# A change to a kernel

A Trainium2 kernel in raw Bass. Each change is traced through the code before it is run; then its result is given, and at the end why.

## The inputs

From the reference program:

~~~python
D_MODEL = 1024
BATCH = 1
SEQ = 256
DEPTH = 2
N_A_LAYERS = DEPTH // 2
N_B_LAYERS = DEPTH - N_A_LAYERS
D_FF = 2816
CONV_WIDTH = 3
N_HEADS = 16
N_KV_GROUPS = 4
HEADS_PER_GROUP = N_HEADS // N_KV_GROUPS
HEAD_DIM = D_MODEL // N_HEADS
N_BRANCH = 3
CMP_BLOCK = 32
CMP_STRIDE = 16
CMP_HIDDEN = 2 * HEAD_DIM
SLC_BLOCK = 64
N_SELECT = 16
WINDOW = 512
Q_BLOCK = 128
N_BUCKETS = 32
MAX_EXACT = N_BUCKETS // 2
MAX_DISTANCE = 4096
EPS = 1e-6
NEG = -1e30
BIG = 1e30
QBLK = 128
NORM_EPS = 1e-6
ROPE_BASE = 10000.0
MAX_POS_OFFSET = 4096
A_HEADS = 8
A_HEAD_DIM = 64
IDX_HEADS = 4
IDX_DIM = 64
DSA_TOPK = 256
A_WIDTH = A_HEADS * A_HEAD_DIM
B_HEADS = 4
B_QK_DIM = 64
B_V_DIM = 128
RET_CHUNK = 128
B_WIDTH = B_HEADS * B_V_DIM
C_HEADS = 4
C_QK_DIM = 64
C_V_DIM = 128
C_WIDTH = C_HEADS * C_V_DIM
D_HEADS = 8
D_NOPE_DIM = 64
D_ROPE_DIM = 32
D_V_DIM = 64
D_Q_LORA = 256
D_KV_LORA = 128
D_WIDTH = D_HEADS * D_V_DIM
EVEN_MIX_WIDTH = A_WIDTH + B_WIDTH
EVEN_IN = sum(EVEN_WIDTHS)
def setup_inputs(seed=0):
    out = dict(first_inputs(seed))
    for name, value in second_inputs(seed + 1).items():
        if name != "x":
            out[name + "_2"] = value
    return out
def setup_inputs(seed=0):
    import zlib
    import numpy as np
    out = dict(_drawn_inputs(seed))
    spreads = {}
    factors = {'ffn2_norm': 3.116,
     'attn_q_norm': 7.746,
     'kv_norm': 5.181,
     'k_norm': 7.448,
     'cmp_pe_k': 4.583,
     'post_norm_2': 3.446,
     'diff_subln_2': 6.727,
     'mla_q_norm_2': 8.0,
     'mla_kv_norm_2': 8.0}
    for name, (base, spread) in spreads.items():
        noise = np.random.default_rng([zlib.crc32(name.encode()), seed]).standard_normal(out[name].shape)
        drawn = base * np.exp(spread * noise) if base else spread * noise
        out[name] = __import__('jax').numpy.asarray(drawn.astype(out[name].dtype))
    for name, factor in factors.items():
        out[name] = (out[name] * factor).astype(out[name].dtype)
    return out
~~~

## The kernel

This version passes the check below. Parts that the changes do not touch are left out, as marked.

~~~python
from contextlib import ExitStack
import numpy as np
import concourse.bass as bass
from concourse import mybir
F32 = mybir.dt.float32
F32R = mybir.dt.float32r
BF16 = mybir.dt.bfloat16
I32 = mybir.dt.int32
ALU = mybir.AluOpType
ACT = mybir.ActivationFunctionType
AX = mybir.AxisListType.X
P = 128
T = 256
# ... lines 14 to 18 left out
ND = 4
# ... lines 20 to 31 left out
C_ID, C_ONE, C_BLK, C_PB, C_PD, C_M, C_DEC, C_FRB, C_FRD, C_PM = (
# ... lines 33 to 74 left out
class Tiles:
    def __init__(self, base, starts):
        self.base, self.starts = base, starts
    def __getitem__(self, key):
        rows, t, cols = key
        return self.base[rows, self.starts[t]:self.starts[t] + T][:, cols]
def build(nc, a, out):
    ctx = ExitStack()
    with ctx:
        def sb(name, shape, dt=F32):
            return ctx.enter_context(nc.sbuf_tensor(name, shape, dt))
        sems = {}
        def S(name):
            if name not in sems:
                sems[name] = ctx.enter_context(nc.semaphore(name))
            return sems[name]
# ... lines 91 to 95 left out
        sqs = sb("sqs", [P, 512])
# ... lines 97 to 106 left out
        gsub, gmq, gmk, gq, gk = par[:, 112:113], par[:, 113:115], par[:, 115:116], par[:, 116:117], par[:, 117:120]
# ... lines 108 to 118 left out
        rt = sb("rt", [P, 512])
        rstd = sb("rstd", [P, 512])
# ... lines 121 to 141 left out
        psum = ctx.enter_context(nc.psum_tensor("psum", [P, 8 * 512], F32))
        bank = [psum[:, 512 * i:512 * (i + 1)] for i in range(8)]
# ... lines 144 to 151 left out
        ident = cst[:, C_ID:C_ID + P]
        blk1 = cst[:, C_BLK:C_BLK + P]
# ... lines 154 to 161 left out
        qT = arena[:, 20:28]
# ... lines 163 to 426 left out
        JOBS = {
            "kv": [fm(0, raw[:, 0:2]), fm(1, raw[:, 2:4]), fm(2, kT[:, 0:2]), nat(3, 0, T, vn[:, 0]),
                   fm(4, kT[:, 2:4]), nat(5, 0, T, vn[:, 1])],
            "q": [fm(0, qT[:, 0:2]), nat(1, 0, 48, gates[:, :, :], ACT.Sigmoid)]
            + [fm(c + 1, qT[:, 2 * c:2 * c + 2]) for c in range(1, 4)],
            "even": [fm(c, bqk[:, 2 * c:2 * c + 2]) for c in range(2)]
            + [fm(2, iq)]
            + [special(3, [("F", 0, lambda w: w[:, 0:P], P), ("F", T, lambda w: w[:, 64:132], 68)],
                       [(ik[64:P], lambda b: b[64:P, 0:T], slice(64, P)),
                        (ik[0:64], lambda b: b[0:64, T:2 * T], slice(0, 64)),
                        (iwT, lambda b: b[64:68, T:2 * T], slice(64, 68))])]
# ... lines 438 to 444 left out
            + [special(1, [("F", 0, lambda w: w[:, 0:P], P)], [(dq[:, 2], lambda b: b[:, 0:T], slice(0, P))])]
            + [special(1, [("F", 0, lambda w: w[:, 64:160], 96)],
                       [(dkr[64:96, :], lambda b: b[64:96, 0:T], slice(64, 96))])]
# ... lines 448 to 465 left out
        def nsa_duos():
            duos = []
            for pair in range(8):
                g, heads = pair // 2, (2 * pair, 2 * pair + 1)
                rows = [slice(0, 64), slice(64, P)]
                q = [qT[r, pair] for r in rows]
                gate = [gates[:, :, 6 * pair + br:6 * pair + br + 4:3].rearrange("p t h -> p h t") for br in range(3)]
                tile = dict(tile=pair, unit=pair, gate=None)
                duos.append(dict(kind="cmp", q=q, k=[kcT[r, g * NC:(g + 1) * NC] for r in rows],
                                 bias=tcmp[:, :].rearrange("p (i n h) -> p h i n", i=2, h=16)[:, 2 * pair:2 * pair + 2],
                                 scale=SQRT_D, v=[vc[:, g * 64:(g + 1) * 64]] * 2, rows=rows, coef=gate[0],
                                 first=True, last=False, **tile))
                for br in range(2):
                    src = [kT if (g % 2) == half else kS for half in range(2)]
                    duos.append(dict(kind="full", q=q, k=[src[i][rows[i], 2 * br + g // 2] for i in range(2)],
                                     bias=t384[:, pair % 2, :, :], scale=SQRT_D,
                                     v=[[vn[:, br, t, g * 64:(g + 1) * 64] for t in range(2)]] * 2, rows=rows,
                                     coef=gate[1 + br], first=False, last=br == 1, **tile))
            return duos
        def even_duos():
            duos = []
            rows = [slice(0, 64), slice(64, P)]
            for pair in range(4):
                duos.append(dict(kind="full", q=[eq[r, pair] for r in rows], k=[ek[r, pair] for r in rows],
                                 bias=dmask[:, None, :].to_broadcast([P, 2, 384]), scale=SQRT_D,
                                 v=[[ev[:, t, h * 64:(h + 1) * 64] for t in range(2)] for h in (2 * pair, 2 * pair + 1)],
                                 rows=rows, coef=None, first=True, last=True, tile=pair, unit=pair, gate=eg[:, pair]))
            return duos
        def odd_duos():
            duos = []
            bias = causal[:, None, :].to_broadcast([P, 2, 384])
            rows = [slice(0, 64), slice(64, P)]
            for h in range(4):
                v = [cv[:, t, h * P:(h + 1) * P] for t in range(2)]
                duos.append(dict(kind="full", q=[cq[r, h] for r in rows], k=[ck[r, h] for r in rows], bias=bias,
                                 scale=SQRT_D, v=[v, v], rows=[slice(0, P)] * 2, coef="lambda", first=True, last=True,
                                 tile=h, unit=h, gate=None))
            for pair in range(4):
                hs = (2 * pair, 2 * pair + 1)
                duos.append(dict(kind="full", q=[q96[0:96, h] for h in hs], k=[k96[0:96, h] for h in hs], bias=bias,
                                 scale=96 ** -0.5, v=[[mv[:, t, h * 64:(h + 1) * 64] for t in range(2)] for h in hs],
                                 rows=rows, coef=None, first=True, last=True, tile=4 + pair, unit=4 + pair,
                                 gate=dg[:, pair]))
            return duos
        STAGES = {"nsa": nsa_duos(), "even": even_duos(), "odd": odd_duos()}
        DBASE, FBASE, UBASE = {}, {}, {}
        m0 = f0 = u0 = 0
        for name, duos in STAGES.items():
            DBASE[name], FBASE[name], UBASE[name] = m0, f0, u0
# ... lines 515 to 519 left out
        TILE_COUNT = {"nsa": {c: c + 1 for c in range(8)}, "even": {0: 9, 1: 10, 2: 11, 3: 12, 4: 13, 5: 13, 6: 14, 7: 14},
                      "odd": {4: 15, 5: 16, 6: 17, 7: 18, 0: 19, 1: 19, 2: 20, 3: 20}}
        @block.tensor
        def _(pe):
            wb = Ring("b")
            n = dict(half=0, rn=0, sq=0, sqn=0, pj=0, ffn=0, hid=0, sa=0, tok=0, copy=0, res=RES)
            mm = nc.tensor.matmul
            pe.sem_inc(wb.free, 2)
            def sum_squares(nacc, w, mat, src=None, dst=None):
                src = sqs[:, :] if src is None else src
                dst = bank[6] if dst is None else dst
                n["sq"] += 1
                pe.wait_ge(S("sq_ready"), n["sq"])
                if dst is bank[6]:
                    pe.wait_ge(S("rt_ready"), n["rn"])
                for t in range(nacc):
# ... lines 536 to 541 stand in the diff
                for j in range(4):
                    n["half"] += 1
                    pe.wait_ge(S("half_ready"), n["half"])
                    m = mm(bank[6][:, 0:T], one1, sqm[:, 2 * j, :], start=j == 0, stop=j == 3)
                m.then_inc(S("ss_ready"), 1)
                n["rn"] += 1
                n["sqn"] += 4
            def sum_pairs():
                pe.wait_ge(S("rt_ready"), n["rn"])
                for j in range(4):
                    pe.wait_ge(S("sqn_ready"), n["sqn"] + j + 1)
                    for t in (2 * j, 2 * j + 1):
                        m = mm(bank[7][:, T:2 * T], one1, sqm[:, t, :], start=t == 0, stop=t == KT - 1)
                m.then_inc(S("ss_ready"), 1)
                n["rn"] += 1
                n["sqn"] += 4
            def turn_rms():
                n["tok"] += 1
                pe.wait_ge(S("rms_ready"), n["tok"])
                for tt in range(2):
                    m = mm(bank[7][:, T - 2 + tt:T - 1 + tt], rln[:, tt * P:(tt + 1) * P], ident[:, 0:1],
                           start=True, stop=True)
                m.then_inc(S("tok_ready"), 1)
            def first_chunk(dsts, cols):
                for k in range(KT):
                    pe.wait_ge(S("gh_ready"), n["hn"] + k + 1)
                    for i, (dst, c) in enumerate(zip(dsts, cols)):
                        wh, wl = c(k)
                        mm(dst, wh, hnh[:, k, :], start=k == 0 and i == 0, stop=False)
                        mm(dst, wl, hnh[:, k, :], start=False, stop=False)
                for k in range(KT):
                    pe.wait_ge(S("hn_ready"), n["hn"] + k + 1)
                    for i, (dst, c) in enumerate(zip(dsts, cols)):
                        m = mm(dst, c(k)[0], hnl[:, k, :], start=False, stop=k == KT - 1 and i == len(dsts) - 1)
                n["hn"] += KT
                return m
            def mm3(dst, wh, wl, xh, xl, start, stop):
                mm(dst, wh, xh, start=start, stop=False)
                mm(dst, wh, xl, start=False, stop=False)
                return mm(dst, wl, xh, start=False, stop=stop)
            def add_rows(i, u, xh, xl, chunks, tiles=None, first=False):
# ... lines 583 to 586 left out
                for o in range(KT):
                    c = slice(o * P, (o + 1) * P)
# ... lines 589 to 593 left out
            def weights(s, g):
                c = slice(g * P, (g + 1) * P)
# ... lines 596 to 602 left out
            def ffn(sums=True, extra=lambda: None, halves=False):
                def up(i, u):
# ... lines 605 to 614 left out
                    for g in range(2):
                        c = slice(g * P, (g + 1) * P)
# ... lines 617 to 640 left out
            def conv():
                def gates_in(i, u):
# ... lines 643 to 650 left out
                    for g, dst in enumerate((bank[b][:, 0:T], bank[b][:, T:2 * T], bank[b + 1][:, 0:T])):
                        if i is FIRST and u == 0 and g < 2:
                            continue
                        if g == 2 and u == 1:
                            pe.wait_ge(S("rt_ready"), n["rn"])
                        if g != 1:
                            pe.wait_ge(S("a_lo"), n["sa"] + 2 * u + g // 2 + 1 + 4 * i)
                        s, c = (n["sa"] + g // 2) % 2, slice(g % 2 * P, g % 2 * P + P)
# ... lines 659 to 675 left out
            def project(name, between=lambda chunk: None):
                jobs = JOBS[name]
                for idx, job in enumerate(jobs):
# ... lines 679 to 695 left out
                    else:
                        for kind, at, cols, m_ in job["parts"]:
                            for k in range(KT):
# ... lines 699 to 702 left out
                                else:
                                    t = slice(m_ * P, (m_ + 1) * P)
# ... lines 705 to 708 left out
                    if idx == 1:
                        turn_rms()
                    if idx == len(jobs) - 1 or jobs[idx + 1]["chunk"] != chunk:
                        between(chunk)
                n["sa"] += len(COLS[name])
            def mix_out(name):
                pe.wait_ge(S("rt_ready"), n["rn"])
                for i, c in enumerate(OUT_ORDER[name]):
                    if c in TILE_COUNT[name]:
                        pe.wait_ge(S("tile_ready"), TILE_COUNT[name][c])
                    add_rows(i // 2, i % 2, hnh[:, c, :], hnl[:, c, :], KT,
                             (row_tile(wbh, wah, i), row_tile(wbl, wal, i)), i == 0)
                n["res"] += RES
                wb.advance(KT)
            def attend(name, between=lambda st: None):
                duos = STAGES[name]
                M, d0, u0_ = len(duos), DBASE[name], UBASE[name]
                for st in range(M + LAG + 1):
                    between(st)
                    if st < M:
                        g, du = d0 + st, duos[st]
                        x0 = 2 * (g % 2)
                        q, k = du["q"], du["k"]
                        if g >= 2:
                            pe.wait_ge(S("max_ready"), g - 1)
                        if du["kind"] == "full":
                            for i in range(2):
                                mm(bank[x0 + i][:, 0:T], q[i][:, P:T], k[i], start=True, stop=True)
                            for i in range(2):
                                x = mm(bank[x0 + i][:, T:384], q[i][:, 0:P], k[i][:, 0:P], start=True, stop=True)
                        else:
                            for t in range(2):
                                for i in range(2):
                                    x = mm(bank[x0 + i][:, t * NC:(t + 1) * NC], q[i][:, t * P:(t + 1) * P], k[i],
                                           start=True, stop=True)
                        x.then_inc(S("s_ready"), 1)
                    if st >= LAG and st - LAG < M:
                        j = st - LAG
                        g, du = d0 + j, duos[j]
# ... lines 748 to 753 left out
                        for i in range(1 if merged else 2):
                            p, b = probs(g)[:, i], bank[6 + i]
                            if du["kind"] == "full":
                                pe.transpose(b[:, 0:P], p[:, T:384], ident)
                                pe.transpose(b[:, P:T], p[:, 0:P], ident)
                                x = pe.transpose(b[:, T:384], p[:, P:T], ident)
                            else:
                                pe.transpose(b[0:NC, 0:P], p[:, 0:NC], ident)
                                x = pe.transpose(b[0:NC, P:T], p[:, NC:2 * NC], ident)
                        x.then_inc(S("pt_ready"), 1)
                    if st >= LAG + 1:
# ... lines 765 to 772 left out
                        rows = du["rows"]
                        if du["kind"] == "cmp":
                            for i in range(2):
                                x = mm(o[rows[i], 0:T], v_[i], pt[i][0:NC, 0:T], start=first, stop=last)
                        elif du["coef"] == "lambda":
                            mm(o[:, 0:T], v_[0][0], pt[0][:, 0:T], start=True, stop=False)
                            x = mm(o[:, P:T], v_[0][1], pt[0][:, T:384], start=False, stop=True)
                        else:
                            for i in range(2):
                                mm(o[rows[i], 0:T], v_[i][0], pt[i][:, 0:T], start=first, stop=False)
                            for i in range(2):
                                x = mm(o[rows[i], P:T], v_[i][1], pt[i][:, T:384], start=False, stop=last)
# ... lines 785 to 789 left out
            for j in range(4):
                for t in range(2):
                    for tt in range(2):
                        x = pe.transpose(bank[j][:, t * T + tt * P:t * T + (tt + 1) * P],
                                         xn[:, tt, (2 * j + t) * P:(2 * j + t + 1) * P], ident)
# ... lines 795 to 797 left out
            mm(bank[7][0:16, 0:EW], rb[:, :], onehot[:, 0:EW], start=True, stop=True).then_inc(S("rows_ready"), 1)
            mm(bank[5][0:16, 0:EW], rb[:, :], onehot[:, EW:2 * EW], start=True, stop=True).then_inc(S("rows_ready"), 1)
# ... lines 800 to 818 left out
            def kv_between(c):
                if c in (3, 5):
                    sum_squares(1, 512, blk1)
            project("kv", kv_between)
            pe.wait_ge(S("cmp_w_loaded"), 32)
            for v in range(2):
                pe.wait_ge(S("blk_ready"), 8 * (v + 1))
                if v == 1:
                    pe.wait_ge(S("rt_ready"), n["rn"])
                for j in range(16):
                    x = mm(bank[7 - v][:, 0:60], w1s[v][:, j, :], blk[:, v, j, :], start=j == 0, stop=j == 15)
                x.then_inc(S("cmp_ready"), 1)
            ffn(sums=False)
            pe.wait_ge(S("hcmp_ready"), 2)
            def q_between(c):
                if c == 0:
                    mm(bank[0][:, 0:60], w2k[:, :], hcmp[:, 0, :], start=True, stop=True)
                    for g in range(4):
# ... lines 837 to 842 stand in the diff
            pe.wait_ge(S("nsa_in"), 1)
# ... lines 844 to 854 stand in the diff
            def index_scores(heads):
                for h in heads:
                    r = slice(64 * (h % 2), 64 * (h % 2) + 64)
                    if h >= 2:
                        pe.wait_ge(S("relu_ready"), h - 1)
                    for tt in range(2):
                        x = mm(bank[h % 2][:, tt * T:(tt + 1) * T], iq[r, h // 2, tt * P:(tt + 1) * P], ik[r, :],
                               start=True, stop=True)
                    x.then_inc(S("idx_ready"), 1)
            def retention_scores(heads):
                for h in heads:
                    r = slice(64 * (h % 2), 64 * (h % 2) + 64)
                    q, k = rot[r, h // 2], rot[r, 2 + h // 2]
# ... lines 868 to 870 left out
                    mm(b[:, 0:T], k[:, 0:P], q, start=True, stop=True)
                    mm(b[:, T:384], k[:, P:T], q[:, P:T], start=True, stop=True).then_inc(S("ret_s"), 1)
            def retention_values(heads):
                for h in heads:
# ... lines 875 to 879 left out
                    mm(o[:, 0:T], bv[:, 0, h * P:(h + 1) * P], p[:, 0:T], start=True, stop=False)
                    mm(o[:, P:T], bv[:, 1, h * P:(h + 1) * P], p[:, T:384], start=False, stop=True
                       ).then_inc(S("ret_o"), 1)
            def even_between(c):
                if c == 2:
                    wait_scaled(pe, PJ["q"] + 2)
                    for j in range(2):
                        x = mm(bank[2 + j][:, :], cst[:, C_PB:C_PB + P],
                               bqk[:, 2 * j:2 * j + 2, :], start=True, stop=True)
                    x.then_inc(S("bswap_ready"), 1)
                elif c == 4:
                    wait_scaled(pe, PJ["q"] + 4)
                    pe.wait_ge(S("rt_ready"), n["rn"])
# ... lines 893 to 902 left out
                elif c == 7:
                    wait_finished(pe, PJ["q"] + 6)
                    pe.wait_ge(S("rt_ready"), n["rn"])
# ... lines 906 to 909 left out
                elif c == 10:
                    pe.wait_ge(S("ret_out"), 4)
                    for j in range(2):
                        x = mm(bank[2 + j][:, :], one1, bqk[:, 2 * j:2 * j + 2, :], start=True, stop=True)
                    x.then_inc(S("gn_sum"), 1)
                elif c in (12, 13):
                    sum_squares(1, 512, one1)
# ... lines 917 to 920 left out
            attend("even")
            mix_out("even")
            sum_residual()
            def odd_between(c):
                if c == 2:
                    sum_squares(2, T, one1)
                elif c == 3:
                    sum_squares(1, T, one1)
                elif c == 4:
                    wait_scaled(pe, PJ["even"] + 3)
                    mm(bank[7][64:96, 0:T], cst[64:96, C_PD + 64:C_PD + 96], dkr[64:96, :], start=True, stop=True
                       ).then_inc(S("dkr_swap"), 1)
                elif c == 5:
                    pe.wait_ge(S("latent_w_loaded"), 32)
                    pe.wait_ge(S("lat_ready"), 1)
                    for h in range(8):
                        for k in range(2):
                            x = mm(bank[h // 2][0:96, h % 2 * T:(h % 2 + 1) * T], uq[:, k, h * 96:(h + 1) * 96],
# ... lines 939 to 941 left out
                elif c == 6:
                    pe.wait_ge(S("rt_ready"), n["rn"])
                    pe.wait_ge(S("dkr_turned"), 1)
                    vcols = ukv.rearrange("p (h c) -> p h c", h=8)[:, :, 64:P]
                    for tt in range(2):
                        x = mm(bank[6 + tt][:, :], dq[:, 2, tt * P:(tt + 1) * P], vcols, start=True, stop=True)
                    x.then_inc(S("mv_mm"), 1)
                elif c == 7:
                    for h in range(8):
                        if h % 2 == 0:
                            pe.wait_ge(S("q96_evac"), h // 2 + 1)
                        x = mm(bank[h // 2][0:64, h % 2 * T:(h % 2 + 1) * T], ukv[:, h * P:h * P + 64],
# ... lines 954 to 956 left out
                elif c == 8:
                    for j in range(4):
                        pe.wait_ge(S("k96_evac"), j + 1)
                        mm(bank[j][0:96, :], cst[0:96, C_PD:C_PD + 96], q96[0:96, 2 * j:2 * j + 2, :],
# ... lines 961 to 963 left out
            def sum_heads(st):
                if st in (9, 10):
                    pe.wait_ge(S("max_ready"), DBASE["odd"] + 7)
# ... lines 967 to 970 left out
            for j in range(4):
                half, tt = j // 2, j % 2
                if Y_BANK[j] == 6:
                    pe.wait_ge(S("rt_ready"), n["rn"])
# ... lines 975 to 987 left out
        def _(act):
# ... lines 989 to 1029 left out
            def squares(srcs, dst=None):
                dst = sqs[:, :] if dst is None else dst
                at = 0
                act.wait_ge(S("ss_ready"), n["rn"])
# ... lines 1034 to 1036 left out
                x.then_inc(S("sq_ready"), 1)
            def take_root(w, inv, dst=None, used=0, src=None):
                dst = rt if dst is None else dst
                src = bank[6] if src is None else src
                act.wait_ge(S("ss_ready"), n["rn"] + 1)
                act.wait_ge(S("rt_used"), n["rn"] - used)
                act.activation(dst[:, 0:w], src[:, 0:w], ACT.Sqrt, bias=eps[:, 0:1], scale=inv
                               ).then_inc(S("rt_ready"), 1)
                n["rn"] += 1
# ... lines 1046 to 1049 left out
            def root_residual(src, wait):
                act.wait_ge(S("ss_ready"), n["rn"])
# ... lines 1052 to 1055 left out
                act.wait_ge(S("ss_ready"), n["rn"] + 1)
                act.wait_ge(S("rt_used"), n["rn"])
                act.activation(rt[:, 0:T], bank[6][:, 0:T], ACT.Sqrt, bias=eps[:, 0:1], scale=1.0 / D
                               ).then_inc(S("rt_ready"), 1)
# ... lines 1060 to 1073 left out
            def deferred_norm(g):
                act.wait_ge(S("ss_ready"), n["rn"])
# ... lines 1076 to 1084 left out
            def root_pairs():
                act.wait_ge(S("ss_ready"), n["rn"] + 1)
                act.wait_ge(S("rt_used"), n["rn"])
                act.activation(rt[:, 0:T], bank[7][:, T:2 * T], ACT.Sqrt, bias=eps[:, 0:1], scale=1.0 / D
                               ).then_inc(S("rt_ready"), 1)
# ... lines 1090 to 1157 left out
            def project(name, between=lambda chunk: None):
                jobs = JOBS[name]
                n["pn"] += 1
                for idx, job in enumerate(jobs):
# ... lines 1162 to 1164 left out
                    if idx == 1:
                        act.wait_ge(S("tok_ready"), n["pn"])
                        link(act.activation(rtok, bank[7][:, T - 2:T], ACT.Copy))
                        act.sem_inc(S("tok_copied"), 1)
# ... lines 1169 to 1195 left out
            def attend(name, behind=lambda st: None):
                duos = STAGES[name]
                M, d0 = len(duos), DBASE[name]
                for st in range(M + LAG + 2):
                    if LAG <= st < M + LAG:
                        g = d0 + st - LAG
                        act.wait_ge(S("pt_ready"), g + 1)
                        if g >= 2:
                            act.wait_ge(S("pv_done"), g - 1)
                        r = slice(2 * (g % 2), 2 * (g % 2) + 2)
                        if duos[st - LAG]["coef"] == "lambda":
                            x = act.activation(ptb[:, 2 * (g % 2), :], bank[6][:, 0:384], ACT.Copy)
                        elif duos[st - LAG]["kind"] == "full":
                            x = act.activation(ptb[:, r, :], two_banks(6, P, 384), ACT.Copy)
                        else:
                            x = act.activation(ptb[0:NC, r, 0:T], two_banks(6, NC, T), ACT.Copy)
                        x.then_inc(S("pt_copied"), 1)
                    if name == "nsa" and st >= LAG + 2 and duos[st - LAG - 2]["last"]:
                        du = duos[st - LAG - 2]
                        act.wait_ge(S("pv_done"), d0 + st - LAG - 1)
                        act.activation(hnh[:, du["tile"], :], bank[4 + du["unit"] % 2][:, 0:T], ACT.Copy
                                       ).then_inc(S("o_hi"), 1)
                    if st < M:
                        g = d0 + st
                        act.wait_ge(S("max_ready"), g + 1)
                        if duos[st]["kind"] == "cmp":
                            p = probs(g)[:, :, 0:2 * NC]
                            x = act.activation(p, p, ACT.Exp)
                        else:
                            for m in range(2):
                                r, p = 2 * (g % ND) + m, probs(g)[:, m]
                                for lo, hi, i in ((0, T, 1), (T, 384, 0)):
                                    x = act.activation(p[:, lo:hi], p[:, lo:hi], ACT.Exp, scale=-1.0,
                                                       bias=nmx[:, r, i:i + 1], accum_out=sm[:, r, i:i + 1])
                        x.then_inc(S("exp_ready"), 1)
                    behind(st)
# ... lines 1232 to 1238 left out
            for half in range(2):
                k = slice(4 * half, 4 * half + 4)
# ... lines 1241 to 1250 left out
            act.sem_inc(S("a_hi"), 1)
# ... lines 1252 to 1255 left out
            act.dma_start(posi[:, :], a["positions_2"].to_broadcast([P, T])).then_inc(S("rest_loaded"), 16)
# ... lines 1257 to 1271 left out
            def kv_between(c):
# ... lines 1273 to 1275 left out
                elif c in (3, 5):
                    take_root(512, 1.0 / 64)
            project("kv", kv_between)
            first_two("ffn")
            act.wait_ge(S("pj_ready"), n["pj"])
            for t in range(KT):
                gained(G_FFN1_1, t)
            for v in range(2):
                act.wait_ge(S("cmp_ready"), v + 1)
                act.activation(hcmp[:, v, :], bank[7 - v][:, 0:60], ACT.Gelu_apprx_tanh).then_inc(S("hcmp_ready"), 1)
            ffn(G_FFN1_1, "q", sums=False)
            deferred_norm(G_MIX_1)
            def q_between(c):
                if c == 0:
                    act.wait_ge(S("kc_ready"), 1)
                    act.activation(vc[:, :], bank[1][0:NC, 0:T], ACT.Copy)
# ... lines 1292 to 1302 stand in the diff
            ffn(G_FFN2_1, "even")
            deferred_norm(G_PRE_0)
            def even_between(c):
                if c == 4:
                    act.wait_ge(S("widx_turned"), 1)
                    act.activation(widx[:, :, :].rearrange("p t h -> p (t h)"), bank[6][:, 0:8], ACT.Copy
                                   ).then_inc(S("widx_ready"), 1)
                if c in (4, 6):
                    for h in (c - 4, c - 3):
                        act.wait_ge(S("idx_ready"), h + 1)
                        if h >= 2:
                            act.wait_ge(S("score_done"), h - 1)
# ... lines 1315 to 1320 left out
                if c in (12, 13):
                    take_root(512, 1.0 / P, (rt, sqs)[c - 12], c - 12)
# ... lines 1323 to 1329 left out
            attend("even")
# ... lines 1331 to 1334 left out
            def odd_between(c):
# ... lines 1336 to 1338 left out
                elif c == 2:
                    take_root(T, 1.0 / 256)
                    squares([(dq[:, 2, :], T)])
                elif c == 3:
                    take_root(T, 1.0 / 128)
# ... lines 1344 to 1362 left out
            def c_norm(st):
                if st in (7, 9):
                    j = (st - 7) // 2
                    act.wait_ge(S("c_out"), j + 1)
                    squares([(cq[:, 2 * j:2 * j + 2, :].rearrange("p t c -> p (t c)"), 512)], (sqs[:, :], rstd[:, :])[j])
                elif st in (10, 11):
                    take_root(512, 1.0 / P, (rt, sqs)[st - 10], st - 10, bank[st - 10])
            attend("odd", c_norm)
# ... lines 1371 to 1378 left out
        def _(v):
            link = Link(v, "dve_link")
            n = dict(rn=0, ffn=0, hid=0, acc=0, sa=0, ra=0, gh=0, sqn=0, pj=0, copy=0)
            v.sem_inc(S("a_free"), 2)
            v.sem_inc(S("hid_ready"), 2)
            v.sem_inc(S("gs_ready"), 2)
            v.sem_inc(S("conv_ready"), 2)
            def inverse_root(w):
                v.wait_ge(S("rt_ready"), n["rn"] + 1)
                link(v.reciprocal(rstd[:, 0:w], rt[:, 0:w]))
                v.sem_inc(S("rt_used"), 1)
                n["rn"] += 1
            def inverse_rms(tokens=False):
                v.wait_ge(S("rt_ready"), n["rn"] + 1)
                link(v.reciprocal(rln, rt[:, 0:T]))
                v.sem_inc(S("rt_used"), 1)
                if tokens:
                    v.sem_inc(S("rms_ready"), 1)
                n["rn"] += 1
            def lo_a(w=T, i=0, u=0):
# ... lines 1399 to 1403 left out
                v.sem_inc(S("a_free"), 1)
# ... lines 1405 to 1446 left out
            def residual(scale, g=None):
# ... lines 1448 to 1454 left out
                v.sem_inc(wb_free, 1)
# ... lines 1456 to 1458 left out
            def post_residual(g, following=None, last=False):
# ... lines 1460 to 1466 left out
                v.sem_inc(wb_free, 1)
# ... lines 1468 to 1485 left out
            def ffn(g, after, sums=True, tasks={}):
# ... lines 1487 to 1489 left out
                def step(i, u, more=True):
                    hs, gs = (n["hid"] + u) % 2, (n["ffn"] + u) % 2
                    v.wait_ge(S("gu_ready"), n["ffn"] + u + 1 + 2 * i)
                    v.tensor_tensor(tmp[:, gs, :].rearrange("p (g c) -> p g c", g=2),
                                    bank[4 + gs][:, :].rearrange("p (g c) -> p g c", g=2),
                                    rln[:, None, :].to_broadcast([P, 2, T]), ALU.mult).then_inc(S("gs_ready"), 1)
# ... lines 1496 to 1526 left out
            def conv(after):
                r2 = rstd[:, 0:T]
                link(v.memset(tmp[:, 0, 0:2], 0.0))
                def first_lows(half):
# ... lines 1531 to 1534 left out
                    if half:
                        x.then_inc(S("a_lo"), 1)
                        v.wait_ge(S("a_lo"), n["sa"] + 1)
                        v.sem_inc(S("a_free"), 1)
# ... lines 1539 to 1563 left out
                def lo_conv(i, u, j):
# ... lines 1565 to 1570 left out
                    v.sem_inc(S("a_free"), 1)
# ... lines 1572 to 1588 left out
            def attend(name, between=lambda st: None, behind=lambda st: None):
# ... lines 1590 to 1592 left out
                for st in range(M + back):
                    between(st)
                    if st < M:
                        g, du = d0 + st, duos[st]
                        x0, r = 2 * (g % 2), slice(2 * (g % ND), 2 * (g % ND) + 2)
                        v.wait_ge(S("s_ready"), g + 1)
# ... lines 1599 to 1618 left out
                    if 1 <= st <= M:
# ... lines 1620 to 1626 left out
                        if du["coef"] is None:
                            v.reciprocal(rs[:, r, :], sm[:, r, :]).then_inc(S("rs_ready"), 1)
# ... lines 1629 to 1652 left out
                    if st >= back and duos[st - back]["last"]:
# ... lines 1654 to 1668 left out
                        if name == "nsa":
                            v.wait_ge(S("o_evac"), u0_ + du["unit"] + 1)
                            v.sem_inc(S("tile_ready"), 1)
# ... lines 1672 to 1674 left out
                        elif tile % 2:
                            v.wait_ge(S("o_evac"), u0_ + du["unit"] + 1)
                            v.sem_inc(S("c_out"), 1)
# ... lines 1678 to 1693 left out
            for half in range(2):
# ... lines 1695 to 1699 left out
                k = slice(4 * half, 4 * half + 4)
# ... lines 1701 to 1704 left out
            v.sem_inc(S("a_lo"), 1)
            v.sem_inc(S("a_free"), 1)
            n["sqn"] += 4
            lo_first("ffn", 1)
            def copy_parameters():
# ... lines 1710 to 1712 left out
                v.sem_inc(S("par_ready"), 1)
            def reduce_angle(ang, col):
# ... lines 1715 to 1722 left out
                v.sem_inc(S("ang_ready"), 1)
# ... lines 1724 to 1741 left out
            def kv_between(c):
                if c in (3, 5):
# ... lines 1744 to 1746 left out
                    link(v.scalar_tensor_tensor(kk, kk, gk[:, 1 + r:2 + r], rstd[:, :], ALU.mult, ALU.mult))
            project("kv", kv_between)
            v.sem_inc(S("kT_ready"), 1)
# ... lines 1750 to 1753 left out
            lo_first("q", 1)
            def normed_queries(j):
                inverse_root(512)
                qq = qT[:, 2 * j:2 * j + 2, :].rearrange("p t c -> p (t c)")
                link(v.scalar_tensor_tensor(qq, qq, gq[:, 0:1], rstd[:, :], ALU.mult, ALU.mult))
            def q_between(c):
                if c == 1:
                    inverse_root(60)
                    link(v.scalar_tensor_tensor(kcT[:, :], kcT[:, :], gk[:, 0:1], rstd[:, 0:60], ALU.mult, ALU.mult))
                elif c in (2, 3):
                    normed_queries(c - 2)
# ... lines 1765 to 1782 stand in the diff
            attend("nsa", late_queries)
            mix_rest("nsa")
            lo_first("ffn", 0)
            residual(1.0, G_FFN2_1)
            lo_first("ffn", 1)
            ffn(G_FFN2_1, "even")
            residual(0.5, G_PRE_0)
            lo_first("even", 1)
            def rotate(i):
                link(v.tensor_tensor(rot[:, i, :], bank[2 + i // 2][:, i % 2 * T:(i % 2 + 1) * T], rope[:, 1, :],
                                     ALU.mult))
                link(v.tensor_tensor(tmp[:, 0, 0:T], bqk[:, i, :], rope[:, 0, :], ALU.mult))
                return link(v.tensor_tensor(rot[:, i, :], rot[:, i, :], tmp[:, 0, 0:T], ALU.add))
            def index_sums(heads):
                for h in heads:
# ... lines 1798 to 1805 left out
                    v.sem_inc(S("score_done"), 1)
# ... lines 1807 to 1812 left out
            def group_root(j):
                v.wait_ge(S("rt_ready"), n["rn"] + 1)
                link(v.reciprocal(rstd[:, 0:512], (rt, sqs)[j][:, 0:512]))
                v.sem_inc(S("rt_used"), 1)
                n["rn"] += 1
            def group_norm(j):
                r2 = bqk[:, 2 * j:2 * j + 2, :].rearrange("p t c -> p (t c)")
                g2 = bg[:, 2 * j:2 * j + 2, :].rearrange("p t c -> p (t c)")
                link(v.tensor_tensor(r2, r2, rstd[:, :], ALU.mult))
# ... lines 1822 to 1836 left out
            def even_between(c):
# ... lines 1838 to 1842 left out
                elif c == 3:
                    rotate(2)
                    rotate(3)
                    v.sem_inc(S("rot_ready"), 1)
# ... lines 1847 to 1859 left out
                elif c == 10:
                    v.wait_ge(S("gn_sum"), 1)
                    for j in range(2):
                        r2 = bqk[:, 2 * j:2 * j + 2, :].rearrange("p t c -> p (t c)")
                        link(v.scalar_tensor_tensor(r2, bank[2 + j][:, :], -1.0 / P, r2, ALU.mult, ALU.add))
                        v.sem_inc(S("gn_centered"), 1)
# ... lines 1866 to 1871 left out
            v.sem_inc(S("dsa_in"), 1)
            attend("even", behind=lambda st: group_root(0) if st == len(STAGES["even"]) else None)
# ... lines 1874 to 1884 left out
            r = slice(64, 96)
# ... lines 1886 to 1893 left out
            def odd_between(c):
                if c == 0:
# ... lines 1896 to 1899 left out
                    v.sem_inc(S("lam_in"), 1)
# ... lines 1901 to 1910 left out
                elif c == 4:
                    v.wait_ge(S("dkr_swap"), 1)
                    link(v.tensor_tensor(tmp[r, 0, 0:T], bank[7][r, 0:T], rope[r, 3, :], ALU.mult))
                    v.sem_inc(S("dkr_turned"), 1)
# ... lines 1915 to 1931 left out
            v.sem_inc(S("odd_in"), 1)
            def c_norm(j):
                v.wait_ge(S("rt_ready"), n["rn"] + (1, 2)[j == 0])
                link(v.reciprocal(rstd[:, 0:512], (rt, sqs)[j][:, 0:512]))
                v.sem_inc(S("rt_used"), 1)
# ... lines 1937 to 1952 left out
        def _(g):
            g.sem_inc(S("b_lo"), 2)
# ... lines 1955 to 1967 left out
            def rows(chunks_):
# ... lines 1969 to 1976 left out
            g.dma_start(lamp[:, :, :], a["diff_lambda_2"].to_broadcast([P, 4, 64])).then_inc(S("lamp_loaded"), 16)
            after_first_a("ffn")
            for c in range(FC):
# ... lines 1980 to 1982 left out
                if c % 2 and c < 16:
                    q = slice(8 * (c - 1), 8 * (c + 1))
                    g.dma_start(fscr[q].rearrange("q h m -> h q m"),
                                frow[0:16, None, 0:BW].to_broadcast([16, 16, BW])).then_inc(S("bias_stored"), 16)
# ... lines 1987 to 2012 left out
            def attend(name):
                for st, du in enumerate(STAGES[name]):
                    g_ = DBASE[name] + st
                    g.wait_ge(S("rs_ready"), g_ + 1)
                    if du["kind"] == "cmp" or du["coef"] == "lambda":
                        continue
                    for i in range(2):
                        r, p = 2 * (g_ % ND) + i, probs(g_)[:, i, 0:T]
                        x = g.tensor_scalar(p, p, rs[:, r, 1:2], None, ALU.mult)
                    x.then_inc(S("p1_scaled"), 1)
# ... lines 2023 to 2056 left out
~~~

## The check

Each version is built for the chip and then run in the instruction-level simulator with its race detector on. The run must end, and the outputs must be finite and agree with the reference within bounds. A version can fail by a data race, a semaphore race, a deadlock, NaN or inf, wrong values, a read of memory that it has not written, or a refusal by the build. The simulator fills memory that was never written with NaN and refuses most reads of bytes that still belong to an earlier tile.

## Change 1, to the kernel above

~~~diff
--- before.py
+++ after.py
@@ -536,6 +536,23 @@
                     m = mm(dst[:, 0:w], mat, src[:, t * w:(t + 1) * w], start=t == 0, stop=t == nacc - 1)
                 m.then_inc(S("ss_ready"), 1)
                 n["rn"] += 1
+            def sum_heads_compact():
+                n["sq"] += 1
+                pe.wait_ge(S("sq_ready"), n["sq"])
+                pe.wait_ge(S("rt_ready"), n["rn"])
+                for r in range(4):
+                    m = mm(bank[6][32 * r:32 * r + 32, 0:P], blk1[:, 48:80], sqs[:, r * P:(r + 1) * P],
+                           start=True, stop=True)
+                m.then_inc(S("ss_ready"), 1)
+                n["rn"] += 1
+            def spread_late(j):
+                pe.wait_ge(S("late_inv"), j + 1)
+                if j >= 1:
+                    pe.wait_ge(S("late_queries"), j)
+                for r in range(4):
+                    rows = slice(32 * r, 32 * r + 32)
+                    m = mm(bank[r][:, 384:512], rstd[rows, T:384], rstd[rows, j * P:(j + 1) * P], start=True, stop=True)
+                m.then_inc(S("late_spread"), 1)
             n["hn"] = 0
             def sum_residual():
                 pe.wait_ge(S("rt_ready"), n["rn"])
@@ -837,6 +854,8 @@
                         x = mm(bank[1][0:NC, g * 64:(g + 1) * 64], hcmp[:, 1, g * NC:(g + 1) * NC], w2v[:, :],
                                start=True, stop=True)
                     x.then_inc(S("kc_ready"), 1)
+                elif c == 4:
+                    sum_heads_compact()
                 else:
                     sum_squares(1, 60 if c == 1 else 512, blk1)
             project("q", q_between)
@@ -844,11 +863,13 @@
             pe.wait_ge(S("swap_kT"), 32)
             def nsa_between(st):
                 if st == 1:
-                    sum_squares(1, 512, blk1)
+                    sum_heads_compact()
                 elif st == 3:
                     pe.wait_ge(S("rt_ready"), n["rn"])
-                elif st in (12, 15, 18, 21):
-                    pe.wait_ge(S("late_queries"), st // 3 - 3)
+                elif st in (6, 11):
+                    spread_late(st // 6)
+                elif st in (12, 18):
+                    pe.wait_ge(S("late_queries"), st // 6 - 1)
             attend("nsa", nsa_between)
             mix_out("nsa")
             ffn()
@@ -1292,11 +1313,11 @@
                     link(act.activation(kcT[:, :], bank[0][:, 0:60], ACT.Copy))
                     squares([(kcT[:, :], 60)])
                 else:
-                    take_root(60 if c == 1 else 512, 1.0 / 64)
+                    take_root({1: 60, 4: P}.get(c, 512), 1.0 / 64)
                     wait_scaled(act, PJ["kv"] + (1 if c == 1 else c + 1))
                     squares(pair(qT, c - 1))
             project("q", q_between)
-            take_root(512, 1.0 / 64, sqs, 1)
+            take_root(P, 1.0 / 64, sqs, 1)
             attend("nsa", lambda st: hi_row(st - 14) if st in (14, 15) else None)
             mix_rest("ffn")
             deferred_norm(G_FFN2_1)
@@ -1765,18 +1786,24 @@
             project("q", q_between)
             wait_finished(v, PJ["q"])
             def late_queries(st):
-                if st in (6, 9, 12, 15):
-                    j, t = 2 + (st - 6) // 6, (st // 3) % 2
-                    if t == 0:
-                        v.wait_ge(S("rt_ready"), n["rn"] + 1)
-                    link(v.reciprocal(rstd[:, 0:T], (rt if j == 2 else sqs)[:, t * T:(t + 1) * T]))
-                    x = v.scalar_tensor_tensor(qT[:, 2 * j + t, :], qT[:, 2 * j + t, :], gq[:, 0:1], rstd[:, 0:T],
-                                               ALU.mult, ALU.mult)
-                    link(x)
+                if st == 2:
+                    link(v.reduce_sum(rstd[:, 384:386], ident[:, 0:P:16].rearrange("p (r h) -> p h r", h=2), AX))
+                    link(v.tensor_copy(rstd[:, T:384].rearrange("p (h c) -> p h c", h=2),
+                                       rstd[:, 384:386, None].to_broadcast([P, 2, 64])))
+                elif st in (3, 5):
+                    j = st // 4
+                    v.wait_ge(S("rt_ready"), n["rn"] + 1)
+                    link(v.reciprocal(rstd[:, j * P:(j + 1) * P], (rt, sqs)[j][:, 0:P]))
+                    v.sem_inc(S("late_inv"), 1)
+                    v.sem_inc(S("rt_used"), 1)
+                    n["rn"] += 1
+                elif st in (8, 13):
+                    j = st // 8 + st // 13
+                    v.wait_ge(S("late_spread"), j)
+                    qq = qT[:, 2 + 2 * j:4 + 2 * j, :].rearrange("p t (h c) -> p (t h) c", h=2)
+                    spread = psum.rearrange("p (b c) -> p b c", c=512)[:, 0:4, 384:512]
+                    link(v.scalar_tensor_tensor(qq, qq, gq[:, 0:1], spread, ALU.mult, ALU.mult))
                     v.sem_inc(S("late_queries"), 1)
-                    if t == 1:
-                        v.sem_inc(S("rt_used"), 1)
-                        n["rn"] += 1
             gc = gates[:, 0, 0:48:3]
             link(v.tensor_scalar(gc, gc, cst[:, C_PM:C_PM + 1], None, ALU.mult))
             v.sem_inc(S("nsa_in"), 1)
~~~

### Trace

1. Hunks in the diff's order.
- PE gains `sum_heads_compact` (bank 6 columns 0:128, `sqs`, `blk1[:, 48:80]`, semaphores sq_ready, rt_ready, ss_ready).
- PE gains `spread_late(j)` (banks 0 to 3 columns 384:512, `rstd`, semaphores late_inv, late_queries, late_spread).
- `q_between` on PE uses the compact sum at c == 4.
- `nsa_between` uses it at st 1, spreads at st 6 and 11, and waits on late_queries at st 12 and 18.
- ACT takes roots of width 128 for the last two query pairs (`rt`, then `sqs`).
- DVE `late_queries` builds a selector at st 2, inverts at st 3 and 5, and scales `qT` at st 8 and 13 from PSUM.

2. Is the compact sum right? `blk1[:, 48:80]` is read as columns 48..79 of the head-block ones matrix: 16 columns of head 0, then 16 of head 1. The product with `sqs[:, r*P:(r+1)*P]` lands at partitions 32r..32r+31. Quadrant r then holds head 0 in rows 0-15 and head 1 in rows 16-31, for token columns r*128 of the flattened (t c) pair. The four outputs start at 0, 32, 64, 96. The PSUM page of the Trainium skill makes the zero region the written quadrants of the bank, so the four `start=True` groups do not clear one another. All 128 rows of columns 0:128 are written before ACT reads them.

3. Do the counts of roots agree? PE sums at c = 1 (60 wide), 2, 3, 4 and st 1. ACT roots at c = 1, 2, 3, 4 have widths 60, 512, 512, 128, and one more of 128 follows into `sqs`. DVE consumes c = 1, then `normed_queries(0)` and `(1)`, then j = 3//4 = 0 from `rt` and j = 5//4 = 1 from `sqs`. Five against five against five. Overwriting `sqs[:, 0:128]` follows the ss_ready that ends PE's read of it.

4. Is the selector right? `ident[:, 0:P:16]` has eight columns, with ones at rows 0, 16, ..., 112. Viewed as (r h) and summed over r, h = 0 gives ones at rows 0, 32, 64, 96 and h = 1 at 16, 48, 80, 112. The copy widens this to `rstd[:, 256:384]`, 64 columns per h. Then `rstd[rows, T:384]` transposed, times `rstd[rows, j*P:(j+1)*P]`, gives row p the inverse from row 32r + 16h(p). The value is right on every partition. Inverses occupy 0:128 and 128:256, clear of the selector. The copy and the reciprocal are linked before `v.sem_inc(S("late_inv"), 1)`.

5. Is the final product legal and well indexed? At st 8, j = 1 + 0 = 1 gives tiles 4:6. At st 13, j = 1 + 1 = 2 gives tiles 6:8. `qq` is [128, 4, 128] with index (t h), matching r. `spread` is [128, 4, 128], the only PSUM input, alongside an SBUF `qq`; the Trainium skill's PSUM page allows one PSUM tensor input to VectorE. Pairs 4 and 5 start at st 12 after late_queries >= 1; pairs 6 and 7 at st 18 after >= 2.

6. Can it deadlock? PE st 6 needs late_inv 1, from DVE st 3. DVE st 8 needs late_spread 1, from PE st 6. PE st 11 needs late_inv 2 (DVE st 5) and late_queries 1 (DVE st 8). DVE st 13 needs late_spread 2 from PE st 11. Reaching DVE between(13) needs scores only through g = 12. Each wait points backwards in stage number, and no cycle appears.

7. Are the bytes at columns 384:512 free? Full scores write 0:256 and 256:384 of `bank[x0 + i]`; cmp scores write less. The second spread overwrites the first only after `pe.wait_ge(S("late_queries"), j)`. So no byte is shared between scores and spread.

8. Are the banks free? Scores of duo g are in banks 2*(g%2) and the next. PE at st 5 passes `pe.wait_ge(S("max_ready"), g - 1)` with g = 5, which proves max_ready >= 4: duos 0 to 3 have been read. Duo 4 sits in banks 0 and 1, duo 5 in banks 2 and 3. The second half of the stage deals with j = st - LAG, and lines 748-753 are left out. At st 6 `between(st)` runs before that stage's max_ready wait, and `spread_late(0)` waits only on late_inv >= 1, which DVE gives at its own st 3, before it has read duos 3, 4 and 5. Hence PE may write banks 0 to 3 at columns 384:512 while DVE reads scores of duo 4 or 5 from the same banks and all quadrants.

9. Does the other direction have an order? DVE at between(8) has read duos 0 to 7 and then reads all four banks. Its wait `late_spread >= 1` orders it after the spread, not against PE's later score matmuls. PE at st 8 needs max_ready >= 7 and at st 9 needs max_ready >= 8, both already met by DVE's reading of duo 7. So PE's score matmuls of duo 8 into banks 0 and 1, and of duo 9 into banks 2 and 3, are free to run during `scalar_tensor_tensor(qq, qq, ..., spread)`. late_queries is waited on by PE only at st 11 and 12, too late to hold them. At st 11 the printed proof is max_ready >= 9, so duos 9 and 10 may still be under reading while the second spread writes. At DVE st 13 the same overlap recurs with duos 13 and 14.

10. Do disjoint columns excuse this? The Trainium skill's PSUM page states that a TensorE write and a VectorE read in one bank and quadrant collide whether or not the bytes overlap, with disjoint columns measured as colliding. The spread uses all 128 partitions, hence every quadrant. No printed semaphore separates these pairs. In the old version the late scaling read `rt` and `sqs` in SBUF, so the hazard is new.

11. A smaller place: the spread's four matmuls use row tiles 0, 32, 64, 96, each into its own bank, so they do not break the row-tile rule among themselves. The `psum.rearrange` form on the tensor itself is described as available, so a build refusal is unlikely.

12. Weighing: values, counts, selector and waits all agree, and bytes are disjoint. What stands is an unordered same-bank access between PE and DVE, in steps 8 and 9, arising on any schedule where nothing else holds PE. The forecast is a PSUM bank conflict, reported as a race. The remaining doubt is whether the detector compares whole banks or only bytes; on bytes alone the version would be expected to pass.

Verdict before the run: it fails with a data race (chance of passing: 42 in 100).

### Result

The version deadlocked.

~~~text
DeadlockException: Deadlock detected!
simulate(): machine quiescent with 39 timeline(s) still parked — deadlock:
  Core 0: DVE waits for PE, PE waits for DVE.
  The program has branches, so an instruction said to be still to come may never run.
  Core 0: DVE is stuck at 
~~~

## Trying a fix

The message says only that DVE and PE wait for each other; the instruction at which DVE is stuck is cut off. `spread_late(st // 6)` passes 6 // 6 = 1 at stage 6 and 11 // 6 = 1 at stage 11, never 0. At stage 6 PE therefore waits for `late_inv` 2, which DVE gives at stage 5, and then for `late_queries` 1. DVE gives that only at stage 8, behind `late_spread` 1, which this very call would raise. PE has not issued the scores of duo 6, so DVE likely stops already at `s_ready` 7. The change's new argument set this off. A repair has to supply 0, then 1, so that the first spread waits only for the first inverse. The other index formulas recount right: 3 // 4 and 5 // 4 give 0, 1; stages 8 and 13 give 1, 2; stages 12 and 18 give 1, 2.

~~~diff
--- before.py
+++ after.py
@@ -868,5 +868,5 @@
                     pe.wait_ge(S("rt_ready"), n["rn"])
                 elif st in (6, 11):
-                    spread_late(st // 6)
+                    spread_late(st // 11)
                 elif st in (12, 18):
                     pe.wait_ge(S("late_queries"), st // 6 - 1)
~~~

6 // 11 = 0 and 11 // 11 = 1, so stage 6 skips the `late_queries` wait and raises `late_spread` 1; DVE passes stage 8, then PE passes stage 11 and DVE stage 13. Both inverse blocks are now used. The risk is what the deadlock hid: the spread and the scores share banks 0 to 3 in disjoint columns, with PE and DVE unordered there. A bank-wide detector would refuse that; a byte-wide one should pass it. Chance of passing: 72 in 100.

The patched version failed with a data race.

~~~text
PsumBankConflict: PSUM bank conflict (core 0): PE WRITE(psum) and the earlier DVE READ(psum) both use PSUM bank 0, partitions 0-31, and nothing orders them: the earlier instruction is DVE instruction #596 and engine PE is only synchronized with DVE instructions through #593. Two engines may not access one 2048-byte PSUM bank within the same 32-partition quadrant at the same time, reads included and whether or not their bytes overlap (here partitions 0-127 on DVE and 0-127 on PE): the bank is one single-ported RAM per partition and the hardware does not arbitrate. On trn2 the NEFF runs to completion and NRT reports TRAINIUM_NC_ERROR_TYPE_PSUM_COLLISION (NRT_EXEC_COMPLETED_WITH_ERR, code 1004), a colliding read can return corrupted data and a colliding Activation or DVE write is mostly dropped; measured for every pairing of a PE write, an Activation read or write and a DVE read or write in one block, clean across quadrants and across banks. Order the two with a semaphore wait, or put them on different banks. (neuron-cc's scheduler fences such pairs, in a pass concourse does not run; Ti
~~~

### A second try, on top of the first

The deadlock is gone and the bank hazard of the trace's steps 8 and 9, which it hid, shows. PE writes bank 0 on partitions 0-127 while DVE #596's read is unordered; PE knows DVE only through #593. Printed waits allow both overlaps: PE at stage 6 proves only `max_ready` 4 before spreading, and after `late_spread` nothing holds scores of duos 8 and 9 while DVE reads all four banks at its stage 8. Stages 11 and 13 repeat this. A repair needs both sides: before a spread at stage s, wait for `max_ready` s, so that every issued duo has been read; before the scores of stages 8 and 13, wait for `late_queries` 1 and 2. Those replace the waits at 12 and 18. DVE's own `s_ready` waits order earlier scores before its spread reads. Moving the waits keeps the layout, whereas banks 4 to 7 carry outputs and transposes.

~~~diff
--- before.py
+++ after.py
@@ -868,7 +868,8 @@
                     pe.wait_ge(S("rt_ready"), n["rn"])
                 elif st in (6, 11):
+                    pe.wait_ge(S("max_ready"), st)
                     spread_late(st // 11)
-                elif st in (12, 18):
-                    pe.wait_ge(S("late_queries"), st // 6 - 1)
+                elif st in (8, 13):
+                    pe.wait_ge(S("late_queries"), st // 6)
             attend("nsa", nsa_between)
             mix_out("nsa")
~~~

Stage 6 waits for duos 0 to 5 and stage 11 for 0 to 10, all scored earlier; 8 // 6 = 1 and 13 // 6 = 2 match DVE's increments, raised before it needs those stages' scores. Queries are ready before duos 12 and 18. The risk is a left-out DVE wait in stage 7 or 12 that needs PE's next stage, which would deadlock, or a PSUM read after `max_ready`; both look unlikely. Chance of passing: 83 in 100.

The patched version passed the check.

The pass confirms the index and, together, the waits on both sides of each spread; neither side was run alone, and nothing was run on a chip. Each spread writes banks 0 to 3, so its order is needed: the patched version cures both faults and gives up PE running ahead at stages 6, 8, 11 and 13. The `late_queries` wait inside `spread_late` is now redundant. That `max_ready` follows DVE's last read of the scores rests on left-out lines. Some PE writes from different row tiles into one bank stay in queue order alone, for example the first spread from `rstd` rows 32-63 and duo 6's scores from rows 64-127 in bank 1; the spread's matmuls use 32 rows and the scores 64, so the PSUM page's rule for row tiles of one tiling mode does not cover them.

## Why change 1 failed

Two rules decide the case. The first comes from the code: a wait whose only increment lies behind it cannot be met. A chip would hang as well; the skill's page on hangs lists unsatisfiable semaphore waits as a cause (not run).

The second is the PSUM page's rule, which the trace applied rightly: a PE write and a DVE read in one bank and quadrant need an order, even on disjoint columns. Before the change the late scaling read `rt` and `sqs` in SBUF, so once the root was ready it waited on no further PE matmul, and it touched no score bank.

The trace in hindsight. Step 6 went wrong. It wrote "PE st 6 needs late_inv 1", taking the two spreads to be j = 0 and 1. Step 3 evaluated `3//4` and `5//4`, and step 5 the indices of stages 8 and 13, but no step evaluated `st // 6` at the spread's own stages.

Step 8's "`spread_late(0)` waits only on late_inv >= 1" and step 9's claim that PE waits on late_queries only at stages 11 and 12 rest on the same error. Step 4 did not see that no spread used the `rstd` slice for j = 0, so tiles 4 and 5 would have got the inverses of tiles 6 and 7. Step 12's "values, counts, selector and waits all agree" repeats both errors.

The bank conflict that steps 8 to 10 forecast was real, but the deadlock hid it: no spread matmul was issued in the first run. It appeared once the index was mended, which also settles step 12's doubt, since between two engines in PSUM the detector compares banks and quadrants, whether or not the bytes overlap. The patched version orders both sides.

To carry over. When a stage number is turned into an index by integer division, evaluate it for every listed stage on each engine, then trace the waits with the values that come out. A deadlock can hide a race behind it: when an extra PE write and DVE read enter banks already in use, order each against the other engine's accesses to the same bank and quadrant, before it and after it.
